# Hybrid layer: convolution, gated recurrence, sparse attention and mixture of experts

A Trainium2 kernel in raw Bass, and a series of changes to it. Each change is traced through the code, then its result is given.

Each engine has its own program inside one `nc.Block`, and hand-placed semaphores order all of them. The sync engine streams weights through a ring of six slots, the tensor engine works in numbered turns on two alternating PSUM banks, and the vector, scalar and GpSimd engines do the elementwise work. For the mixture of experts, each selected token gets a rank within its expert, `find_slots` turns ranks 0 to 63 into one-hot slots, and 16 pairs of experts gather, transform and add back their tokens in PSUM banks 4 to 7. If the fullest expert has more than `CAP` tokens, a branch runs all 32 experts over all 256 tokens and adds each result to `h`, weighted by `g_over`.

## The inputs

The reference program's inputs, by name, type and shape:

~~~text
x: float32 [1, 256, 1024]
ln_in_g: float32 [1024]
ln_in_b: float32 [1024]
w_in: float32 [1, 1024, 7620]
b_in: float32 [1, 7620]
conv_dw: float32 [1, 31, 512]
conv_b: float32 [1, 512]
conv_ln_g: float32 [1, 512]
conv_ln_b: float32 [1, 512]
w_conv_proj: float32 [1, 512, 1024]
hgrn_gamma: float32 [1, 512]
hgrn_norm_g: float32 [1, 512]
w_rnn_proj: float32 [1, 512, 1024]
kv_norm_g: float32 [1, 128]
w_uv: float32 [1, 8, 128, 64]
w_att_proj: float32 [1, 512, 1024]
rel_bias: float32 [32, 8]
w_out: float32 [1, 1024, 1024]
ln_mix_g: float32 [1, 1024]
ln_mix_b: float32 [1, 1024]
router_w: float32 [1, 1024, 32]
router_b: float32 [1, 32]
w_expert_gu: float32 [1, 32, 1024, 512]
w_expert_dn: float32 [1, 32, 256, 1024]
w_shared_gu: float32 [1, 1024, 512]
w_shared_dn: float32 [1, 256, 1024]
ln_ffn_g: float32 [1, 1024]
ln_ffn_b: float32 [1, 1024]
~~~

## The kernel

This version passes the check below. Parts that the changes do not touch are left out, as marked.

~~~python
import math
from contextlib import ExitStack
import concourse.bass as bass
from concourse import mybir
F32 = mybir.dt.float32
I32 = mybir.dt.int32
U8 = mybir.dt.uint8
ALU = mybir.AluOpType
ACT = mybir.ActivationFunctionType
AX = mybir.AxisListType
P = 128
D = 1024
SEQ = 256
TB = SEQ // P
KD = D // P
D_CONV = 512
TAPS = 31
TAPS_FIRST, TAPS_SECOND = 19, 23
NH_R = 4
NH_A = 8
NH_I = 4
D_IDX = 64
TOPK = 64
NBUCKET = 32
NDIST = 384
NE = 32
TOPE = 4
F_E = 256
ROUTE_SCALE = 2.5
ALPHA = 2.0 ** 0.25
EPS = 1e-5
CAP = 64
NPAIR = NE // 2
COL_RQ, COL_RF, COL_RI, COL_RG = 1024, 1536, 2048, 2560
COL_AQ, COL_IDX, COL_GATE = 3072, 4096, 4548
N_IDX_COLS = COL_GATE - COL_IDX
WSLOTS = 6
SLOT = 4096
BANNED = -3.0e38
TAKEN = -3.4e38
OFF = -1.0e30
TINY = 2.0 ** -60
POOL_F = 22912
HALVES = [1, 2, 4, 8, 16, 32, 64]
def build(nc, x, ln_in_g, ln_in_b, w_in, b_in, conv_dw, conv_b, conv_ln_g, conv_ln_b, w_conv_proj,
# ... lines 46 to 48 left out
    bias_by_dist = nc.dram_tensor("bias_by_dist", (NH_A, NDIST), F32, kind="Internal")
    bias_ap = bias_by_dist.ap()
    ctx = ExitStack()
    with ctx:
        def sb(name, shape, dt=F32):
            return ctx.enter_context(nc.sbuf_tensor(name, shape, dt))
        def sem(name):
            return ctx.enter_context(nc.semaphore(name))
# ... lines 57 to 69 left out
        def part(n):
            used[0] += n
            assert used[0] <= POOL_F, used
            return pool[:, used[0] - n:used[0]]
        gb_conv = part(2 * D + 160)
        gb = gb_conv[:, 0:2 * D].rearrange("p (a d) -> p a d", a=2)
        UW = SEQ + TAPS - 1
# ... lines 77 to 113 left out
        def hd(t, i):
            return t[:, i * SEQ:(i + 1) * SEQ]
        EXTRA = 6048
        extra_slots = [pool[:, EXTRA + SLOT * i:EXTRA + SLOT * (i + 1)] for i in range(3)]
        regions = {"late": [2208, EXTRA], "early": [EXTRA + 3 * SLOT, 21408], "biases": [21920, POOL_F]}
        def mpart(region, *shape):
# ... lines 120 to 124 left out
            if len(shape) == 2:
                return v.rearrange("p (a b) -> p a b", a=shape[0])
            if len(shape) == 3:
                return v.rearrange("p (a b c) -> p a b c", a=shape[0], b=shape[1])
            return v
        xT = mpart("late", KD, 2 * CAP)
        yo = mpart("late", D)
        hid_s = mpart("late", 2, SEQ)
        silu_s = mpart("late", 2, SEQ)
        rw = mpart("early", KD, NE)
        slot_of = [mpart("early", TB, 2 * CAP) for _ in range(3)]
        slot_gate = [mpart("early", TB, 2 * CAP) for _ in range(3)]
        hid = mpart("early", F_E)
        silu_e = mpart("early", F_E)
        hg = [mpart(region, 2 * F_E) for region in ("late", "early", "biases")]
        scores = mpart("biases", TB, NE)
        biased = mpart("biases", TB, NE)
        sel = mpart("biases", TB, NE)
        gate = mpart("biases", TB, NE)
        rank_in = mpart("biases", TB, NE)
        top8 = mpart("biases", TB, 8)
        wsum = mpart("biases", TB)
        rb = mpart("biases", NE)
        cmax = mpart("biases", 1)
        iota_c = mpart("late", CAP)
        g_over = mpart("early", TB, NE)
        count = sb("count", [1, 1], I32)
        ps = ctx.enter_context(nc.psum_tensor("ps", [P, 8, 512], F32))
        def banks(a, n=1):
            return ps[:, a:a + n, :].rearrange("p b n -> p (b n)")
        s_x = sem("x_loaded"); s_gb = sem("ln_in_params_loaded"); s_par = sem("param_rows_loaded"); s_rp = sem("other_small_params_loaded")
        s_con = sem("consts_loaded"); s_lm = sem("level_masks_loaded")
# ... lines 157 to 179 left out
        s_dl = sem("level_diff_ready"); s_el = sem("level_decay_ready"); s_xy = sem("level_xy_ready")
        s_pl = sem("level_products_ready"); s_pc = sem("level_products_taken")
        s_on = sem("rnn_o_in_psum"); s_osq = sem("rnn_o_squares_ready"); s_ms = sem("rnn_ms_ready")
        s_rdg = sem("rnn_rstd_diagonal"); s_rsp = sem("rnn_rstd_spread")
        s_ot = sem("rnn_oT_ready")
        s_mg = sem("merged_ready"); s_rs = sem("mix_residual_ready")
        s_gb2 = sem("ln_mix_params_loaded"); s_gb3 = sem("ln_ffn_params_loaded")
        s_h2 = sem("h2_ready"); s_h2Tp = sem("h2T_in_psum"); s_h2T = sem("h2T_ready")
        s_ro = sem("router_loaded"); s_rl = sem("router_logits_ready"); s_rsg = sem("router_scores_ready")
        s_sel = sem("selection_ready"); s_rk = sem("ranks_ready"); s_cnt = sem("count_ready")
        s_ssl = sem("shared_silu_ready"); s_sh = sem("shared_hidden_ready"); s_sdn = sem("shared_down_ready")
        s_S = sem("slots_ready"); s_xp = sem("xT_in_psum"); s_xc = sem("xT_ready"); s_gu = sem("expert_up_ready")
        s_sl = sem("expert_silu_ready"); s_hid = sem("expert_hidden_ready"); s_htp = sem("hidden_and_gates_in_psum")
        s_hg = sem("hidden_and_gates_ready"); s_dn = sem("expert_down_ready"); s_yo = sem("expert_out_ready")
        s_add = sem("expert_out_added"); s_Sf = sem("slots_found"); s_acc = sem("residual_ready")
        o_w = sem("over_weights_loaded"); o_up = sem("over_up_ready"); o_sl = sem("over_silu_ready")
        o_h = sem("over_hidden_ready"); o_dn = sem("over_down_ready"); o_acc = sem("over_added")
        s_y = sem("out_ready"); s_out = sem("out_stored")
        q_v = sem("vector_order"); q_a = sem("scalar_order"); q_g = sem("gpsimd_order")
        def strip(w, c0, n=512):
            return w[:, c0:c0 + n].rearrange("(k p) n -> p k n", p=P)
        w_in2 = w_in[0]
        stream = [(strip(w_in2, COL_IDX, N_IDX_COLS), KD, N_IDX_COLS)]
        free_at = [3]
        for c0, last in ((0, 7), (512, 7), (COL_AQ, 9), (COL_AQ + 512, 11), (COL_RF, 13), (COL_RQ, 15),
                         (COL_RI, 17), (COL_RG, 19)):
            stream.append((strip(w_in2, c0), KD, 512))
            free_at.append(last)
        BRANCH = [(2, w_att_proj), (0, w_conv_proj), (1, w_rnn_proj)]
        T_BR = [19, 27, 35]
        for (g, w), t0 in zip(BRANCH, T_BR):
            stream.append((w[0].rearrange("(k p) n -> p k n", p=P), 4, D))
            free_at.append(t0 + 8)
            for half in range(2):
                stream.append((strip(w_in2, COL_GATE + g * D + half * 512), KD, 512))
                free_at.append(t0 + 4 * half + 4)
        I_BR = [9, 12, 15]
        I_OUT = 18
        T_OUT = 43
        for half in range(2):
            stream.append((strip(w_out[0], half * 512), KD, 512))
            free_at.append(T_OUT + 3 + half)
        I_SGU, I_SDN = 20, 21
        stream.append((strip(w_shared_gu[0], 0), KD, 512))
        stream.append((w_shared_dn[0].rearrange("(k p) n -> p k n", p=P), 2, D))
        T_SH = T_OUT + 4
        free_at += [T_SH + 2, None]
        assert len(stream) == 22
        def slot(n, k, w):
            s = n % WSLOTS
            return ring[:, s * SLOT:s * SLOT + k * w].rearrange("p (k n) -> p k n", k=k)
        def arrived(eng, n):
            eng.wait_ge(s_w[n % WSLOTS], 16 * (n // WSLOTS + 1))
        PAIR_SLOTS = [(6, 7, 8), (4, 5, 0), (1, 2, 3)]
        def wslot(s):
            return ring[:, s * SLOT:(s + 1) * SLOT] if s < WSLOTS else extra_slots[s - WSLOTS]
        def pair_item(i, q, j):
            s = PAIR_SLOTS[q][j]
            before_it = len([n for n in range(len(stream)) if n % WSLOTS == s])
            return s, (i + before_it + 1) * 16
        gu_d = w_expert_gu[0].rearrange("e (k p) n -> e p k n", p=P)
        dn_d = w_expert_dn[0].rearrange("e (f p) n -> e p f n", p=P)
        COUNT_MAX = SEQ
        def over(eng):
            eng.wait_ge(s_cnt, 1)
            return eng.value_load(count[0:1, 0:1], min_val=0, max_val=COUNT_MAX) > CAP
        prow = fz[:, 0:P]
        dw_rows = fz[:, P:P + 512]
        bdist = ls[:, 0:NDIST]
        buckets = ls[:, NDIST:2 * NDIST]
        relb = ls[:, 2 * NDIST:2 * NDIST + NH_A]
        B_RQ, B_RF, B_RG, B_AQ = COL_RQ // P, COL_RF // P, COL_RG // P, COL_AQ // P
        B_GATE, B_CB, B_CG, B_CLB, B_GAM, B_NG, B_QI, B_KI = 32, 56, 60, 64, 68, 72, 76, 78
        def col(i):
            return params[:, i:i + 1]
        lb_a, lb_ln = small[:, 0:4], small[:, 4:8]
        lb = small[:, 8:12]
        minus_half = small[:, 56:57]
        ssq, crs = small[:, 12:14], small[:, 14:16]
        rrs = small[:, 64:72]
        m8 = small[:, 16:24]
        nmax = small[:, 24:40]
        esum = small[:, 40:56]
        def after_first(eng, s, value, i):
            if not (isinstance(i, int) and i == 0):
                eng.wait_ge(s, value)
        block = ctx.enter_context(nc.Block())
        @block.sync
        def _(sp):
            for b in range(TB):
                sp.dma_start(h[:, b, :], x[0, b * P:(b + 1) * P, :]).then_inc(s_x, 16)
            sp.dma_start(prow[0:32, :], b_in[0, 0:4096].rearrange("(m p) -> m p", p=P)).then_inc(s_par, 16)
            sp.dma_start(prow[32:56, :], b_in[0, COL_GATE:COL_GATE + 3072].rearrange("(m p) -> m p", p=P)).then_inc(s_par, 16)
            for r, a in ((56, conv_b), (60, conv_ln_g), (64, conv_ln_b), (68, hgrn_gamma), (72, hgrn_norm_g)):
                sp.dma_start(prow[r:r + 4, :], a[0].rearrange("(m p) -> m p", p=P)).then_inc(s_par, 16)
            sp.dma_start(prow[76:78, :], b_in[0, COL_IDX + 128:COL_IDX + 384].rearrange("(m p) -> m p", p=P)).then_inc(s_par, 16)
            for z in range(2):
                sp.dma_start(prow[78:79, 64 * z:64 * z + 64],
                             b_in[0, COL_IDX + 384:COL_IDX + 448].rearrange("(m p) -> m p", p=64)).then_inc(s_par, 16)
            def load_item(i, q, j):
                s, _ = pair_item(0, q, j)
                if j < 2:
                    sp.dma_start(wslot(s).rearrange("p (k n) -> p k n", k=KD),
                                 gu_d[i * 6 + (2 * q + j)]).then_inc(s_w[s], 16)
                else:
                    sp.dma_start(wslot(s).rearrange("p (e f n) -> p e f n", e=2, f=2),
                                 dn_d[bass.ds(i * 6 + 2 * q, 2)].rearrange("e p f n -> p e f n")).then_inc(s_w[s], 16)
            def load_pair(i, q):
                for j in range(3):
                    sp.wait_ge(s_dn if j == 2 else s_gu, i * 3 + (q - 2))
                    load_item(i, q, j)
            for n, (src, k, w) in enumerate(stream):
                if n == 16:
                    sp.wait_ge(s_on, 1)
                    load_item(0, 0, 0)
                if n == 18:
                    sp.wait_ge(s_ot, 1)
                    load_item(0, 0, 2)
                if n >= WSLOTS:
                    sp.wait_ge(s_turn, free_at[n - WSLOTS])
                sp.dma_start(slot(n, k, w), src).then_inc(s_w[n % WSLOTS], 16)
            sp.wait_ge(s_turn, T_OUT)
            load_item(0, 0, 1)
            for q in range(1, 3):
                for j in range(3):
                    n = 16 + 3 * (q - 1) + j
                    if n < 21:
                        sp.wait_ge(s_turn, free_at[n])
                    else:
                        sp.wait_ge(s_sdn, 1)
                    load_item(0, q, j)
# ... lines 311 to 316 left out
                def load(e):
                    after_first(sp, o_dn, e, e)
                    sp.dma_start(wslot(0).rearrange("p (k n) -> p k n", k=KD), gu_d[e]).then_inc(o_w, 16)
                    sp.dma_start(wslot(1)[:, 0:2 * D].rearrange("p (f n) -> p f n", f=2), dn_d[e]).then_inc(o_w, 16)
# ... lines 321 to 328 left out
        def _(pool_e):
            def rows(ap, n):
                return ap.rearrange("(a n) -> a n", a=1).to_broadcast((P, n))
            powers = [0]
            def power(t):
                powers[0] += 1
                pool_e.wait_ge(s_pin, powers[0])
                pool_e.tensor_tensor(t, t, minus_half.to_broadcast((P, t.shape[1])), ALU.pow).then_inc(s_pout, 1)
# ... lines 337 to 365 left out
            pool_e.wait_ge(s_mg, 8)
            pool_e.iota(iota_c, [[1, CAP]], base=0, channel_multiplier=0,
                        allow_small_or_imprecise_dtypes=True).then_inc(q_g, 1)
            for b in range(TB):
# ... lines 370 to 378 left out
            def link(ins):
                q[0] += 1
                ins.then_inc(q_a, 1)
                act.wait_ge(q_a, q[0])
# ... lines 383 to 399 left out
            def evac(t, outs, sem_out):
                act.wait_ge(s_turn, t + 1)
                for n, (dst, bias) in enumerate(outs):
                    ins = nc.scalar.activation(dst, banks(t % 2)[:, n * SEQ:(n + 1) * SEQ], ACT.Identity, bias=bias)
                    ins.then_inc(sem_out, 1)
                done[sem_out] = done.get(sem_out, 0) + len(outs)
                act.wait_ge(sem_out, done[sem_out])
                act.sem_inc(s_free[t % 2], 1)
# ... lines 408 to 410 left out
            def conv_gate(c):
                t = 3 + c
                act.wait_ge(s_turn, t + 1)
                if c >= 2:
                    act.wait_ge(s_u, c - 1)
                nc.scalar.activation(gate_tmp[:, c % 2, :], banks(t % 2)[:, SEQ:2 * SEQ], ACT.Sigmoid,
                                     bias=col(4 + c)).then_inc(s_sig, 1)
# ... lines 418 to 436 left out
            def exps(b):
                lg, w = (logits0, P) if b == 0 else (logits1, SEQ)
                act.wait_ge(s_la, b + 1)
                for hh in range(NH_A):
                    ins = nc.scalar.activation(lg[:, hh, :], lg[:, hh, :], ACT.Exp, bias=nmax[:, 8 * b + hh:8 * b + hh + 1],
                                               accum_out=esum[:, 8 * b + hh:8 * b + hh + 1])
                ins.then_inc(s_ex, 1)
# ... lines 444 to 478 left out
            def branch_gate(br, m):
                t = T_BR[br] + m
                n = 8 * br + m
                act.wait_ge(s_turn, t + 1)
                if n >= 2:
                    act.wait_ge(s_mg, n - 1)
                else:
                    act.wait_ge(s_u, 3 + n)
                nc.scalar.activation(gate_tmp[:, n % 2, :], banks(t % 2)[:, 0:SEQ], ACT.Tanh, scale=0.5,
                                     bias=col(B_GATE + 8 * BRANCH[br][0] + m)).then_inc(s_sig, 1)
            def decay(lv):
                act.wait_ge(s_dl, lv + 1)
                e = (fz, ls)[lv % 2]
                nc.scalar.activation(e, e, ACT.Exp).then_inc(s_el, 1)
# ... lines 493 to 521 left out
            def pair(i, q, last=False):
                p = i * 3 + q
                act.wait_ge(s_gu, p + 1)
                if not (isinstance(p, int) and p == 0):
                    act.wait_ge(s_hid, p)
                nc.scalar.activation(silu_e, banks(2)[:, 0:F_E], ACT.Silu).then_inc(s_sl, 1)
                if not last:
                    act.wait_ge(s_xp, p + 2)
                    nc.scalar.copy(xT.rearrange("p k s -> p (k s)"), banks(0, 2)).then_inc(s_xc, 1)
                act.wait_ge(s_htp, p + 1)
                if not (isinstance(p, int) and p < 3):
                    act.wait_ge(s_add, p - 2)
                nc.scalar.copy(hg[q], banks(3)).then_inc(s_hg, 1)
# ... lines 535 to 541 left out
                def over_silu(e):
                    act.wait_ge(o_up, e + 1)
                    after_first(act, o_h, e, e)
                    nc.scalar.activation(silu_s.rearrange("p f t -> p (f t)"), banks(0), ACT.Silu).then_inc(o_sl, 1)
# ... lines 546 to 549 left out
        def _(dve):
            q = [0]
            V = nc.vector
            def step(ins):
                q[0] += 1
                ins.then_inc(q_v, 1)
            def sync():
                dve.wait_ge(q_v, q[0])
            def link(ins):
                step(ins)
                sync()
            def rsqrt(dst, src, scale=1.0, eps=EPS):
                rs[0] += 1
                V.tensor_scalar(dst, src, scale, eps, ALU.mult, ALU.add).then_inc(s_pin, 1)
                dve.wait_ge(s_pout, rs[0])
            rs = [0]
            def layer_norm(t, i, done, eps=EPS, stats_done=False):
                if not stats_done:
                    for half in range(2):
                        step(V.bn_stats(stats[:, 2 * i + half, :], t[:, half * 512:(half + 1) * 512]))
                sync()
                link(V.bn_aggr(mv[:, i, :], stats[:, 2 * i:2 * i + 2, :].rearrange("p a s -> p (a s)")))
                rsqrt(rstd[:, i:i + 1], mv[:, i, 1:2], eps=eps)
                link(V.tensor_scalar(t, t, mv[:, i, 0:1], rstd[:, i:i + 1], ALU.subtract, ALU.mult))
                link(V.tensor_tensor(t, t, gb[:, 0, :], ALU.mult))
                V.tensor_tensor(t, t, gb[:, 1, :], ALU.add).then_inc(done, 1)
            dve.wait_ge(s_gb, 32)
            dve.wait_ge(s_x, 32)
# ... lines 578 to 584 left out
            dve.wait_ge(s_pr, 1)
            link(V.tensor_scalar(params[:, B_GATE:B_GATE + 24], params[:, B_GATE:B_GATE + 24], 0.5, None, ALU.mult))
            link(V.tensor_tensor(lb, params[:, B_GAM:B_GAM + 4], params[:, B_GAM:B_GAM + 4], ALU.subtract))
            dve.sem_inc(s_lbv, 1)
# ... lines 589 to 591 left out
            link(V.tensor_tensor(lb, lb, lb, ALU.subtract))
            link(V.tensor_scalar(lb_a, lb, TINY, None, ALU.max))
            dve.sem_inc(s_lbv, 1)
            dve.wait_ge(s_lba, 2)
            link(V.tensor_scalar(lb, lb, TINY, OFF, ALU.is_lt, ALU.mult))
            link(V.tensor_tensor(lb_a, lb_a, lb, ALU.add))
            dve.wait_ge(s_turn, 1)
            dve.wait_ge(s_rp, 16 * 7)
            for b in range(TB):
                step(V.tensor_tensor(c_tok_major[:, b, :], banks(0)[:, 256 * b:256 * b + 128], row_bias[:, 0:128], ALU.add))
                step(V.tensor_tensor(wi[:, b, :], banks(0)[:, 256 * b + 128:256 * b + 132], row_bias[:, 128:132], ALU.add))
            sync()
            dve.sem_inc(s_free[0], 1)
# ... lines 605 to 607 left out
            sync()
            link(V.tensor_reduce(ssq, cum[:, 0:256].rearrange("p (b c) -> p b c", b=TB), AX.X, ALU.add))
            rsqrt(crs, ssq, 1.0 / P)
            for b in range(TB):
                V.scalar_tensor_tensor(c_tok_major[:, b, :], c_tok_major[:, b, :], crs[:, b:b + 1], kvg,
                                       ALU.mult, ALU.mult).then_inc(s_cr, 1)
            def conv_in(c):
                t = 3 + c
                dve.wait_ge(s_sig, c + 1)
                V.scalar_tensor_tensor(u_pad[:, c, TAPS - 1:UW], banks(t % 2)[:, 0:SEQ], col(c),
                                       gate_tmp[:, c % 2, :], ALU.add, ALU.mult).then_inc(s_u, 1)
                dve.wait_ge(s_u, c + 1)
                dve.sem_inc(s_free[t % 2], 1)
            def top_keys(b):
                w = (b + 1) * P
                sc = score[:, 0:w]
                dve.wait_ge(s_relu, b + 1)
                link(V.tensor_scalar(sc, relu_i[:, 0, 0:w], wi[:, b, 0:1], None, ALU.mult))
                for hh in range(1, NH_I):
                    w_h = 2 * (hh % 2) + hh // 2
                    ins = V.scalar_tensor_tensor(sc, relu_i[:, hh, 0:w], wi[:, b, w_h:w_h + 1], sc, ALU.mult, ALU.add)
                    if hh < NH_I - 1:
                        link(ins)
# ... lines 631 to 636 left out
                link(V.tensor_scalar(sel_add[:, b, 0:w], sc, (BANNED + TAKEN) / 2, OFF, ALU.is_gt, ALU.mult))
                link(V.tensor_tensor(sel_add[:, b, b * P:w], sel_add[:, b, b * P:w], never, ALU.add))
            dve.wait_ge(s_con, 16)
            dve.wait_ge(s_pr, 2)
# ... lines 641 to 646 left out
            def conv_taps(first, end):
                sync()
                since = q[0]
                for k in range(first, end):
                    for c in range(4):
                        src = u_pad[:, c, k:k + SEQ]
                        if k == 0:
                            ins = V.tensor_scalar(conv[:, c, :], src, dw[:, c, 0:1], col(B_CB + c), ALU.mult, ALU.add)
                        else:
                            if q[0] - 3 > since:
                                dve.wait_ge(q_v, q[0] - 3)
                            ins = V.scalar_tensor_tensor(conv[:, c, :], src, dw[:, c, k:k + 1], conv[:, c, :], ALU.mult, ALU.add)
                        if k == TAPS - 1 and c == 3:
                            ins.then_inc(s_conv, 1)
# ... lines 661 to 664 left out
            for b, (lg, w, bk) in enumerate(((logits0, P, 2), (logits1, SEQ, 4))):
# ... lines 666 to 668 left out
                tb_ = dist_bias[:, :, 0:w][:, :, ::-1]
                link(V.scalar_tensor_tensor(lg, src, float(P) ** -0.5, tb_, ALU.mult, ALU.add))
                link(V.tensor_tensor(lg, lg, sel_add[:, b:b + 1, 0:w].to_broadcast((P, NH_A, w)), ALU.add))
                V.tensor_reduce(nmax[:, 8 * b:8 * b + 8], lg, AX.X, ALU.max, negate=True).then_inc(s_la, 1)
            dve.wait_ge(s_rf, 4)
# ... lines 674 to 683 left out
            for i in range(4):
                step(V.tensor_scalar(hd(ls, i), hd(ls, i), lb_ln[:, i:i + 1], None, ALU.add))
            sync()
            for i in range(4):
                step(V.tensor_scalar(hd(fz, i), hd(ls, i), lb_a[:, i:i + 1], None, ALU.subtract))
            sync()
            V.scalar_tensor_tensor(fz, fz, -1.0, fz, ALU.mult, ALU.min).then_inc(s_hp, 1)
            dve.wait_ge(s_ha, 3)
            for i in range(4):
                step(V.scalar_tensor_tensor(hd(ls, i), hd(ls, i), lb_a[:, i:i + 1], hd(fz, i), ALU.max, ALU.add))
            sync()
            for n in range(8):
                step(V.tensor_tensor_scan(cum[:, n * P:(n + 1) * P], ones, ls[:, n * P:(n + 1) * P], 0.0, ALU.mult, ALU.add))
            sync()
            for b in range(TB):
                t = 15 + b
                dve.wait_ge(s_turn, t + 1)
                V.tensor_tensor(v_tok[:, b, :], banks(t % 2), ri_bias, ALU.add).then_inc(s_rv, 1)
                dve.wait_ge(s_rv, b + 1)
                dve.sem_inc(s_free[t % 2], 1)
# ... lines 704 to 723 left out
            def level_xy(lv):
                e = (fz, ls)[lv % 2]
                dve.wait_ge(s_el, lv + 1)
                if lv >= 2:
                    dve.wait_ge(s_pl, lv - 1 + 1)
                step(V.tensor_tensor(Xl[lv % 2], e, qT, ALU.mult))
                V.tensor_tensor(Yl[lv % 2], e, kT, ALU.mult).then_inc(s_xy, 1)
            inner_f = inner.rearrange("p h c t -> p (h c) t")
            def take(n):
                bk = 2 + 2 * (n % 2)
                dve.wait_ge(s_pl, n + 1)
                m = level_mask[:, n:n + 1, :].to_broadcast((P, 8, P))
                V.copy_predicated(inner_f, m, banks(bk, 2).rearrange("p (n t) -> p n t", n=8)).then_inc(s_pc, 1)
            def merge(br, m):
# ... lines 738 to 741 left out
                if br == 0:
                    V.scalar_tensor_tensor(merged[:, m, :], gate_tmp[:, n % 2, :], 1.0, y, ALU.add, ALU.mult).then_inc(s_mg, 1)
                    dve.wait_ge(s_mg, n + 1)
                    dve.sem_inc(s_free[t % 2], 1)
                else:
                    link(V.scalar_tensor_tensor(gate_tmp[:, n % 2, :], gate_tmp[:, n % 2, :], 1.0, y, ALU.add, ALU.mult))
                    dve.sem_inc(s_free[t % 2], 1)
                    V.tensor_tensor(merged[:, m, :], merged[:, m, :], gate_tmp[:, n % 2, :], ALU.add).then_inc(s_mg, 1)
            def diagonals(dst, cols, n):
                return V.tensor_tensor(dst.rearrange("p (n t) -> p n t", n=n), consts[:, 0:1, :].to_broadcast((P, n, P)),
                                       cols.rearrange("p (n o) -> p n o", o=1).to_broadcast((P, n, P)), ALU.mult)
            def over_blocks(row):
                return row.rearrange("p (o t) -> p o t", o=1).to_broadcast((P, 4, SEQ))
            dve.wait_ge(s_uvp, 1)
            link(V.memset(t_region[:, 0:1024], 0.0))
# ... lines 757 to 768 left out
                    V.tensor_tensor(conv, conv, over_blocks(banks(7)[:, 0:SEQ]), ALU.subtract).then_inc(s_cen, 1)
                    dve.wait_ge(s_cen, 1)
                    V.tensor_tensor(conv_sq, conv, conv, ALU.mult).then_inc(s_sqr, 1)
                if m == 3:
                    dve.wait_ge(s_var, 1)
                    rsqrt(crs, banks(7)[:, SEQ:SEQ + TB])
                    diagonals(cvs[:, 0:SEQ], crs, TB).then_inc(s_cdg, 1)
                if m == 5:
                    dve.wait_ge(s_csp, 1)
                    V.tensor_tensor(conv, conv, over_blocks(banks(7)[:, SEQ:2 * SEQ]), ALU.mult).then_inc(s_cn, 1)
            dve.wait_ge(s_pl, 9)
            V.tensor_copy(inter.rearrange("p h t -> p (h t)"), banks(2)).then_inc(s_pc, 1)
            for m in range(KD):
                merge(1, m)
                if m == 2:
                    dve.wait_ge(s_ms, 1)
                    rsqrt(rrs, banks(2)[:, 0:8])
                    diagonals(ls, rrs, 8).then_inc(s_rdg, 1)
                if m == 4:
                    dve.wait_ge(s_rsp, 1)
                    link(V.tensor_tensor(ls, banks(4, 2), sgT, ALU.mult))
                    for i in range(4):
                        ins = V.scalar_tensor_tensor(oT_rnn[:, i, :], banks(6, 2)[:, i * SEQ:(i + 1) * SEQ],
                                                     col(B_NG + i), hd(ls, i), ALU.mult, ALU.mult)
                        if i < 3:
                            step(ins)
                    ins.then_inc(s_ot, 1)
            for m in range(KD):
                merge(2, m)
            for b in range(TB):
                for half in range(2):
                    n = 2 * b + half
                    t = T_OUT + n
                    dve.wait_ge(s_turn, t + 1)
                    hh = h[:, b, half * 512:(half + 1) * 512]
                    V.scalar_tensor_tensor(hh, hh, 2 * ALPHA, banks(t % 2), ALU.mult, ALU.add).then_inc(s_rs, 1)
                    dve.wait_ge(s_rs, n + 1)
                    dve.sem_inc(s_free[t % 2], 1)
                    step(V.bn_stats(stats[:, 2 * b + half, :], hh))
                if b == 0:
                    dve.wait_ge(s_gb2, 32)
                layer_norm(h[:, b, :], b, s_h2, eps=4 * EPS, stats_done=True)
            dve.wait_ge(s_h2Tp, 2)
            V.tensor_copy(hT[:, 4:8, P:SEQ], banks(5).rearrange("p (k t) -> p k t", k=4)).then_inc(s_h2T, 1)
            dve.wait_ge(s_rsg, 1)
            dve.wait_ge(s_ro, 32)
            dve.wait_ge(q_g, 3)
            link(V.tensor_tensor(biased, scores, rb.rearrange("p (o e) -> p o e", o=1).to_broadcast((P, TB, NE)), ALU.add))
            for b in range(TB):
                step(V.max(top8[:, b, :], biased[:, b, :]))
            sync()
            link(V.memset(top8[:, :, TOPE:8], -BANNED))
            for b in range(TB):
                step(V.match_replace(biased[:, b, :], top8[:, b, :], biased[:, b, :], TAKEN))
            sync()
            V.tensor_scalar(sel, biased, (BANNED + TAKEN) / 2, None, ALU.is_lt).then_inc(s_sel, 1)
            dve.wait_ge(s_sel, 1)
            link(V.tensor_tensor(gate, scores, sel, ALU.mult))
            link(V.tensor_reduce(wsum, gate, AX.X, ALU.add))
            link(V.reciprocal(wsum, wsum))
            link(V.scalar_tensor_tensor(gate, gate, ROUTE_SCALE, wsum.rearrange("p (b o) -> p b o", o=1).to_broadcast((P, TB, NE)),
                                        ALU.mult, ALU.mult))
            link(V.tensor_scalar(rank_in, sel, -1000.0, 1000.0, ALU.mult, ALU.add))
            dve.wait_ge(s_rk, 1)
            link(V.tensor_tensor(rank_in, rank_in, banks(3)[:, 0:2 * NE].rearrange("p (b e) -> p b e", b=TB), ALU.add))
            def find_slots(n, e0, q_n):
                full = (P, 2, CAP)
                experts = slice(e0, e0 + 2) if isinstance(e0, int) else bass.ds(e0, 2)
                so = slot_of[q_n].rearrange("p b (e c) -> p b e c", e=2)
                sg = slot_gate[q_n].rearrange("p b (e c) -> p b e c", e=2)
                for b in range(TB):
                    V.tensor_tensor(so[:, b], rank_in[:, b, experts].rearrange("p (e o) -> p e o", o=1).to_broadcast(full),
                                    iota_c.rearrange("p (o c) -> p o c", o=1).to_broadcast(full), ALU.is_equal).then_inc(s_Sf, 1)
                dve.wait_ge(s_Sf, n * 2 + 2)
                for b in range(TB):
                    V.tensor_tensor(sg[:, b], so[:, b], gate[:, b, experts].rearrange("p (e o) -> p e o", o=1).to_broadcast(full),
                                    ALU.mult).then_inc(s_S, 1)
            find_slots(0, 0, 0)
            link(V.tensor_reduce(cmax[0:1, :], banks(3)[0:1, 64:64 + NE], AX.X, ALU.max))
            V.tensor_copy(count[:, :], cmax[0:1, :]).then_inc(s_cnt, 1)
            dve.wait_ge(s_ssl, 1)
            dve.wait_ge(s_turn, T_SH + 2)
            V.tensor_tensor(hid_s.rearrange("p f t -> p (f t)"), silu_s.rearrange("p f t -> p (f t)"), banks((T_SH + 1) % 2),
                            ALU.mult).then_inc(s_sh, 1)
            link(V.tensor_scalar(g_over, rank_in, float(CAP), None, ALU.is_ge))
            link(V.tensor_tensor(g_over, g_over, gate, ALU.mult))
            def pair(i, q_, last=False):
                p = i * 3 + q_
                if not last:
                    if not (isinstance(p, int) and p < 2):
                        dve.wait_ge(s_htp, p - 1)
                    find_slots(p + 1, i * 6 + (2 * q_ + 2), (q_ + 1) % 3)
                dve.wait_ge(s_sl, p + 1)
                if not (isinstance(p, int) and p == 0):
                    dve.wait_ge(s_htp, p)
                V.tensor_tensor(hid, silu_e, banks(2)[:, F_E:2 * F_E], ALU.mult).then_inc(s_hid, 1)
                dve.wait_ge(s_dn, p + 1)
                if not (isinstance(p, int) and p == 0):
                    dve.wait_ge(s_add, p)
                V.tensor_copy(yo, banks(0, 2)).then_inc(s_yo, 1)
            for q_ in range(3):
                pair(0, q_)
            with dve.Fori(1, NPAIR // 3) as i:
                for q_ in range(3):
                    pair(i, q_)
            pair(NPAIR // 3, 0, last=True)
            for b in range(TB):
                dve.wait_ge(s_add, NPAIR + b)
                V.scalar_tensor_tensor(h[:, b, :], h[:, b, :], ALPHA, banks(4 + 2 * b, 2), ALU.mult, ALU.add).then_inc(s_acc, 1)
            with dve.If(over(dve)):
                dve.wait_ge(s_acc, TB)
                with dve.Fori(0, NE) as e:
                    dve.wait_ge(o_sl, e + 1)
                    V.tensor_tensor(hid_s.rearrange("p f t -> p (f t)"), silu_s.rearrange("p f t -> p (f t)"), banks(1),
                                    ALU.mult).then_inc(o_h, 1)
                    dve.wait_ge(o_dn, e + 1)
                    for b in range(TB):
                        V.scalar_tensor_tensor(h[:, b, :], banks(4 + 2 * b, 2), g_over[:, b, bass.ds(e, 1)], h[:, b, :],
                                               ALU.mult, ALU.add).then_inc(o_acc, 1)
                    dve.wait_ge(o_acc, e * 2 + 2)
            dve.wait_ge(s_acc, TB)
            dve.wait_ge(s_gb3, 32)
            for b in range(TB):
                layer_norm(h[:, b, :], b, s_y)
        @block.tensor
        def _(pe):
            T = nc.tensor
            turns_on = [0, 0]
            def start_turn(t):
                if turns_on[t % 2]:
                    pe.wait_ge(s_free[t % 2], turns_on[t % 2])
                turns_on[t % 2] += 1
            def transpose_h(ready, done):
                for bank in range(4):
                    for kk in range(2):
                        for b in range(TB):
                            if bank == 0 and kk == 0:
                                pe.wait_ge(ready, b + 1)
                            ins = T.transpose(banks(2 + bank)[:, kk * SEQ + b * P:kk * SEQ + (b + 1) * P],
                                              h[:, b, (2 * bank + kk) * P:(2 * bank + kk + 1) * P], ident)
                    ins.then_inc(done, 1)
            def feat(dst, w, c0, m=P, src=hT, nk=KD):
                for k in range(nk):
                    ins = T.matmul(dst, w[:, k, c0:c0 + m], src[:, k, :], start=(k == 0), stop=(k == nk - 1))
                return ins
            def tokm(dst, w, c0, n, b, src=hT, nk=KD):
                for k in range(nk):
                    ins = T.matmul(dst, src[:, k, b * P:(b + 1) * P], w[:, k, c0:c0 + n], start=(k == 0), stop=(k == nk - 1))
                return ins
            pe.wait_ge(s_par, 16 * 10)
            pe.wait_ge(s_rp, 16 * 7)
# ... lines 920 to 962 left out
            def two_blocks(t, item, c0):
                arrived(pe, item)
                start_turn(t)
                w = slot(item, KD, 512)
                feat(banks(t % 2)[:, 0:SEQ], w, c0)
                feat(banks(t % 2)[:, SEQ:2 * SEQ], w, c0 + P).then_inc(s_turn, 1)
# ... lines 969 to 983 left out
            def probs_T(n, b, sblk, bk):
                lg = logits0 if b == 0 else logits1
                pe.wait_ge(s_pn, b + 1)
                if n == 2:
                    pe.wait_ge(s_pT, 1)
                for hh in range(NH_A):
                    ins = T.transpose(banks(bk, 2)[:, hh * P:(hh + 1) * P], lg[:, hh, sblk * P:(sblk + 1) * P], ident)
                ins.then_inc(s_pTp, 1)
# ... lines 992 to 1019 left out
            def level(n):
# ... lines 1021 to 1023 left out
                if n == 0:
                    pe.wait_ge(s_rq, 4)
                    pe.wait_ge(s_ha, 2)
                    X, Y = qT, kT
                else:
                    pe.wait_ge(s_xy, n)
                    X, Y = Xl[(n - 1) % 2], Yl[(n - 1) % 2]
# ... lines 1031 to 1113 left out
            def shared_up(g):
                t = T_SH + g
                start_turn(t)
                feat(banks(t % 2)[:, 0:SEQ], slot(I_SGU, KD, 512), 2 * g * P)
                feat(banks(t % 2)[:, SEQ:2 * SEQ], slot(I_SGU, KD, 512), (2 * g + 1) * P).then_inc(s_turn, 1)
# ... lines 1119 to 1127 left out
            def gather(q):
                for k in range(KD):
                    for b in range(TB):
                        ins = T.matmul(banks(0, 2)[:, k * P:(k + 1) * P], h[:, b, k * P:(k + 1) * P], slot_of[q][:, b, :],
                                       start=(b == 0), stop=(b == 1))
                ins.then_inc(s_xp, 1)
            def add_out(q, last=False):
                for b in range(TB):
                    for half in range(2):
                        ins = T.matmul(banks(4 + 2 * b + half), hg[q][:, F_E + b * P:F_E + (b + 1) * P],
                                       yo[:, half * 512:(half + 1) * 512], start=False, stop=last)
                    if last:
                        ins.then_inc(s_add, 1)
                if not last:
                    ins.then_inc(s_add, 1)
            def pair(i, q, last=False):
                p = i * 3 + q
                first = isinstance(p, int) and p == 0
                for e in range(2):
                    s, v = pair_item(i, q, e)
                    pe.wait_ge(s_w[s], v)
                pe.wait_ge(s_xc, p + 1)
                if not first:
                    pe.wait_ge(s_hid, p)
                for k in range(KD):
                    for e in range(2):
                        w = wslot(PAIR_SLOTS[q][e]).rearrange("p (k n) -> p k n", k=KD)
                        ins = T.matmul(banks(2)[e * CAP:(e + 1) * CAP, :], xT[:, k, e * CAP:(e + 1) * CAP], w[:, k, :],
                                       start=(k == 0), stop=(k == KD - 1))
                ins.then_inc(s_gu, 1)
                if not last:
                    pe.wait_ge(s_S, p * 2 + 4)
                    if not first:
                        pe.wait_ge(s_yo, p)
                    gather((q + 1) % 3)
                pe.wait_ge(s_hid, p + 1)
                if not first:
                    pe.wait_ge(s_hg, p)
                for f in range(2):
                    T.transpose(banks(3)[:, f * P:(f + 1) * P], hid[:, f * P:(f + 1) * P], ident)
                for b in range(TB):
                    ins = T.transpose(banks(3)[:, F_E + b * P:F_E + (b + 1) * P], slot_gate[q][:, b, :], ident)
                ins.then_inc(s_htp, 1)
                if not first:
                    pe.wait_ge(s_yo, p)
                    add_out((q + 2) % 3)
                s, v = pair_item(i, q, 2)
                pe.wait_ge(s_w[s], v)
                pe.wait_ge(s_hg, p + 1)
                if last:
                    pe.wait_ge(s_yo, p)
                else:
                    pe.wait_ge(s_xc, p + 2)
                w = wslot(s).rearrange("p (e f n) -> p e f n", e=2, f=2)
                for half in range(2):
                    for f in range(2):
                        for e in range(2):
                            ins = T.matmul(banks(half)[e * CAP:(e + 1) * CAP, :], hg[q][:, f * P + e * CAP:f * P + (e + 1) * CAP],
                                           w[:, e, f, half * 512:(half + 1) * 512], start=(f == 0), stop=(f == 1))
                ins.then_inc(s_dn, 1)
# ... lines 1188 to 1225 left out
_INS = ["x", "ln_in_g", "ln_in_b", "w_in", "b_in", "conv_dw", "conv_b", "conv_ln_g", "conv_ln_b", "w_conv_proj",
# ... lines 1227 to 1229 left out
def shape_constants():
    import numpy as np
    a, b = np.arange(P)[:, None], np.arange(P)[None, :]
    tables = np.stack([a == b, np.ones((P, P)), a < b, np.where(b <= a, 3.0e38, BANNED), np.where(b <= a, 0.0, OFF),
                       np.full((P, P), 1 / D_CONV), np.full((P, P), 1 / P)], axis=1).astype(np.float32)
# ... lines 1235 to 1239 left out
    bucket = np.where(dist < exact, dist, np.minimum(large, NBUCKET - 1))
    onehot = (bucket[None, :] == np.arange(NBUCKET)[:, None]).astype(np.float32)
    return {"c_f32": tables, "c_level": np.stack(level, axis=1).astype(np.float32), "c_onehot": onehot}
def kernel(**inputs):
    import numpy as np
# ... lines 1245 to 1248 left out
    for name, a in [(n, np.ascontiguousarray(inputs[n])) for n in _INS] + list(shape_constants().items()):
        arrays[f"in_{name}"] = a
        args[name] = nc.dram_tensor(f"in_{name}", a.shape, mybir.dt.from_np(a.dtype), kind="ExternalInput").ap()
    args["out"] = nc.dram_tensor("out_0", (1, SEQ, D), F32, kind="ExternalOutput").ap()
    build(nc, **args)
    r = run_bass_kernel_spmd(nc, [arrays], core_ids=[0])
    return r.results[0]["out_0"]
~~~

## The check

Each version is built for the chip and then run in the instruction-level simulator with its race detector on. The run must end, and the outputs must be finite and agree with the reference within bounds. A version can fail by a data race (a PSUM bank conflict among them), a semaphore race, a deadlock, NaN or inf, wrong values, a read of memory that it has not written, or a refusal by the build. The simulator fills memory that was never written with NaN and refuses most reads of bytes that still belong to an earlier tile.

## Change 1, to the kernel above

~~~diff
--- before.py
+++ after.py
@@ -242,7 +242,7 @@
         COUNT_MAX = SEQ
         def over(eng):
             eng.wait_ge(s_cnt, 1)
-            return eng.value_load(count[0:1, 0:1], min_val=0, max_val=COUNT_MAX) > CAP
+            return eng.value_load(count[0:1, 0:1], min_val=0, max_val=COUNT_MAX) > 20
         prow = fz[:, 0:P]
         dw_rows = fz[:, P:P + 512]
         bdist = ls[:, 0:NDIST]
@@ -850,7 +850,7 @@
             dve.wait_ge(s_turn, T_SH + 2)
             V.tensor_tensor(hid_s.rearrange("p f t -> p (f t)"), silu_s.rearrange("p f t -> p (f t)"), banks((T_SH + 1) % 2),
                             ALU.mult).then_inc(s_sh, 1)
-            link(V.tensor_scalar(g_over, rank_in, float(CAP), None, ALU.is_ge))
+            link(V.tensor_scalar(g_over, rank_in, 20.0, None, ALU.is_ge))
             link(V.tensor_tensor(g_over, g_over, gate, ALU.mult))
             def pair(i, q_, last=False):
                 p = i * 3 + q_
~~~

The change lowers two thresholds from `CAP` to 20: the count above which `over` enters the overflow branch, and the rank from which `g_over` keeps a token's gate. Two things are to be checked: whether each selected token's expert output reaches `h` exactly once, through either `find_slots` or `g_over`, and whether every engine that calls `over` takes the same branch and its `o_` semaphore counts balance.

Before the ranks are added, `rank_in` is 0 for a selected token and 1000 for any other, so a selected token ends up holding its rank in its expert. `find_slots` compares it with `iota_c`, which holds 0 to 63, and `slot_gate` takes the full `gate` at each match; `add_out` carries these into banks 4 to 7 and from there into `h`. `g_over` now keeps the full `gate` from rank 20 on. Ranks 20 to 63 belong to both sets.

All callers of `over` read the same `count` after `s_cnt`, so they branch alike. Each trip raises `o_sl` and `o_h` once and `o_acc` twice, against printed waits for `e + 1`, `e` and `e * 2 + 2`; no threshold enters these counts. Four experts for each of 256 tokens make 1024 selections over 32 experts, so `count` is 32 or more and the branch runs. Its line `V.scalar_tensor_tensor(h[:, b, :], banks(4 + 2 * b, 2), g_over[:, b, bass.ds(e, 1)], h[:, b, :],` then adds tokens of rank 20 to 63 a second time, and their output rows are wrong.

Verdict: it gives wrong values.

Result: the version gave wrong values.

~~~text
output 0 (1, 256, 1024): relative error 1.758e-01 (under 2e-2 is asked for); farthest at (0, 248, 426): -1.1126500368118286 for 0.3458101451396942
~~~

## Change 2, to the kernel above

~~~diff
--- before.py
+++ after.py
@@ -831,6 +831,8 @@
             link(V.tensor_scalar(rank_in, sel, -1000.0, 1000.0, ALU.mult, ALU.add))
             dve.wait_ge(s_rk, 1)
             link(V.tensor_tensor(rank_in, rank_in, banks(3)[:, 0:2 * NE].rearrange("p (b e) -> p b e", b=TB), ALU.add))
+            link(V.tensor_scalar(biased, rank_in, 20.0, 5000.0, ALU.is_ge, ALU.mult))
+            link(V.tensor_tensor(rank_in, rank_in, biased, ALU.add))
             def find_slots(n, e0, q_n):
                 full = (P, 2, CAP)
                 experts = slice(e0, e0 + 2) if isinstance(e0, int) else bass.ds(e0, 2)
@@ -850,7 +852,7 @@
             dve.wait_ge(s_turn, T_SH + 2)
             V.tensor_tensor(hid_s.rearrange("p f t -> p (f t)"), silu_s.rearrange("p f t -> p (f t)"), banks((T_SH + 1) % 2),
                             ALU.mult).then_inc(s_sh, 1)
-            link(V.tensor_scalar(g_over, rank_in, float(CAP), None, ALU.is_ge))
+            link(V.tensor_scalar(g_over, rank_in, 20.0, None, ALU.is_ge))
             link(V.tensor_tensor(g_over, g_over, gate, ALU.mult))
             def pair(i, q_, last=False):
                 p = i * 3 + q_
~~~

The change adds 5000 to every `rank_in` entry of 20 or more, using `biased` as scratch, and lets `g_over` keep gates from rank 20, while `over` still compares `count` with `CAP`. Two things are to be checked: whether `biased` has no reader left when it is overwritten, and whether the overflow branch runs whenever some selected token matches no entry of `iota_c`.

The last printed reader of the old `biased` is `V.tensor_scalar(sel, biased, (BANNED + TAKEN) / 2, None, ALU.is_lt).then_inc(s_sel, 1)`, and `dve.wait_ge(s_sel, 1)` follows it on the same engine. The overwrite stands further down, behind `s_rk`. Both new lines are `link` calls, which wait on `q_v`, so the product has landed before the sum reads it. The scratch use is safe.

A selected token of rank 20 now holds 5020, while `iota_c` ends at 63. For ranks from 20 on, `slot_of` and `slot_gate` are therefore zero, and only `g_over` still carries the gate. After its product with `gate`, only the overflow branch reads `g_over`, and `over` compares `count`, the load of the fullest expert, with 64.

1024 selections over 32 experts average 32, so the fullest expert has 32 or more tokens and ranks 20 to 31 exist in it. A load of 32 to 64, the range the 64 slots are sized for, skips the branch: `h` goes from `s_acc` straight to `layer_norm`, and the expert outputs of those tokens are missing.

Verdict: it gives wrong values.

Result: the version gave wrong values.

~~~text
output 0 (1, 256, 1024): relative error 2.104e-01 (under 2e-2 is asked for); farthest at (0, 248, 426): 2.1323726177215576 for 0.3458101451396942
~~~

## Change 3, to the kernel above

This one passes the check and is taken as given; a later change starts from it.

~~~diff
--- before.py
+++ after.py
@@ -242,7 +242,7 @@
         COUNT_MAX = SEQ
         def over(eng):
             eng.wait_ge(s_cnt, 1)
-            return eng.value_load(count[0:1, 0:1], min_val=0, max_val=COUNT_MAX) > CAP
+            return eng.value_load(count[0:1, 0:1], min_val=0, max_val=COUNT_MAX) > 20
         prow = fz[:, 0:P]
         dw_rows = fz[:, P:P + 512]
         bdist = ls[:, 0:NDIST]
@@ -831,6 +831,8 @@
             link(V.tensor_scalar(rank_in, sel, -1000.0, 1000.0, ALU.mult, ALU.add))
             dve.wait_ge(s_rk, 1)
             link(V.tensor_tensor(rank_in, rank_in, banks(3)[:, 0:2 * NE].rearrange("p (b e) -> p b e", b=TB), ALU.add))
+            link(V.tensor_scalar(biased, rank_in, 20.0, 5000.0, ALU.is_ge, ALU.mult))
+            link(V.tensor_tensor(rank_in, rank_in, biased, ALU.add))
             def find_slots(n, e0, q_n):
                 full = (P, 2, CAP)
                 experts = slice(e0, e0 + 2) if isinstance(e0, int) else bass.ds(e0, 2)
@@ -850,7 +852,7 @@
             dve.wait_ge(s_turn, T_SH + 2)
             V.tensor_tensor(hid_s.rearrange("p f t -> p (f t)"), silu_s.rearrange("p f t -> p (f t)"), banks((T_SH + 1) % 2),
                             ALU.mult).then_inc(s_sh, 1)
-            link(V.tensor_scalar(g_over, rank_in, float(CAP), None, ALU.is_ge))
+            link(V.tensor_scalar(g_over, rank_in, 20.0, None, ALU.is_ge))
             link(V.tensor_tensor(g_over, g_over, gate, ALU.mult))
             def pair(i, q_, last=False):
                 p = i * 3 + q_
~~~

## Change 4, on top of change 3

~~~diff
--- before.py
+++ after.py
@@ -852,7 +852,7 @@
             dve.wait_ge(s_turn, T_SH + 2)
             V.tensor_tensor(hid_s.rearrange("p f t -> p (f t)"), silu_s.rearrange("p f t -> p (f t)"), banks((T_SH + 1) % 2),
                             ALU.mult).then_inc(s_sh, 1)
-            link(V.tensor_scalar(g_over, rank_in, 20.0, None, ALU.is_ge))
+            link(V.tensor_scalar(g_over, rank_in, float(CAP), None, ALU.is_ge))
             link(V.tensor_tensor(g_over, g_over, gate, ALU.mult))
             def pair(i, q_, last=False):
                 p = i * 3 + q_
~~~

The change puts the threshold at which `g_over` keeps a gate back from 20 to `CAP`, leaving the 5000 shift of `rank_in` and the limit of 20 in `over`. Two things are to be checked: whether every selected token that `find_slots` leaves out still has a `rank_in` of at least `CAP`, and whether `g_over` is computed from `rank_in` after the shift has landed.

In the version it starts from, a selected token of rank 0 to 19 keeps that number in `rank_in`, and one of rank 20 to 255 holds 5020 to 5255. `find_slots` matches 0 to 63, so it takes the first group and leaves out the second. No selected token holds a value from 20 to 63 or from 64 to 5019. A test at 64 therefore picks the same tokens as a test at 20. Unselected tokens pass both tests, but their `gate` is `scores` times a `sel` of 0. `over` compares `count` with 20, and 1024 selections over 32 experts make `count` 32 or more, so the branch that reads `g_over` runs.

The shift is `link(V.tensor_tensor(rank_in, rank_in, biased, ALU.add))`. `link` raises `q_v` and makes the vector engine wait for that value before it goes on. The `g_over` line comes later in the same program, and no printed line between them writes `rank_in`. The comparison reads the shifted values, and every token left out of the slots is added once.

Verdict: it passes the check.

Result: the version passed the check.

## Change 5, on top of change 4

~~~diff
--- before.py
+++ after.py
@@ -831,8 +831,6 @@
             link(V.tensor_scalar(rank_in, sel, -1000.0, 1000.0, ALU.mult, ALU.add))
             dve.wait_ge(s_rk, 1)
             link(V.tensor_tensor(rank_in, rank_in, banks(3)[:, 0:2 * NE].rearrange("p (b e) -> p b e", b=TB), ALU.add))
-            link(V.tensor_scalar(biased, rank_in, 20.0, 5000.0, ALU.is_ge, ALU.mult))
-            link(V.tensor_tensor(rank_in, rank_in, biased, ALU.add))
             def find_slots(n, e0, q_n):
                 full = (P, 2, CAP)
                 experts = slice(e0, e0 + 2) if isinstance(e0, int) else bass.ds(e0, 2)
~~~

The change removes the two instructions that add 5000 to `rank_in` entries of 20 or more, leaving `g_over` at `CAP` and `over` at 20. Two things are to be checked: whether selected tokens of rank 20 to 63 are added to `h` exactly once, and whether the overflow branch leaves `h` correct when `count` exceeds 20 but no rank reaches `CAP`.

Without the shift, `rank_in` holds the plain rank of a selected token. `iota_c` holds 0 to 63, so `find_slots` gives every rank in that range one slot with its full `gate`. `g_over` tests `ALU.is_ge` against `float(CAP)`, which is 64. Ranks 20 to 63 fail that test and reach `h` through `add_out` alone; ranks from 64 on match no slot and reach it through `g_over` alone. The two sets meet without overlap or gap.

1024 selections over 32 experts make `count` 32 or more, so `over` is true and all 32 trips run. With no rank at 64, the test gives 0 for each selected token. For an unselected one, whose `rank_in` is 1000 or more, it gives 1, but `gate` is `scores` times a `sel` of 0. `g_over` is then zero everywhere, and each trip adds zero times a finite expert output to `h`. `dve.wait_ge(s_acc, TB)` precedes the trips, and `dve.wait_ge(o_acc, e * 2 + 2)` closes each one before `layer_norm`. `h` keeps its values; the branch costs time only.

Verdict: it passes the check.

Result: the version passed the check.
